# A change to a kernel

A Trainium2 kernel in raw Bass. Each change is traced through the code before it is run; then its result is given, and at the end why.

## The inputs

From the reference program:

~~~python
D_MODEL = 1024
BATCH = 1
SEQ = 256
DEPTH = 1
PLE_DIM = 256
HEAD_DIM = 64
D_MIX = D_MODEL
SB_HEADS = D_MIX // 2 // HEAD_DIM
RET_HEADS = D_MIX // 2 // HEAD_DIM
SB_WIDTH = SB_HEADS * HEAD_DIM
RET_WIDTH = RET_HEADS * HEAD_DIM
D_IN = 3 * SB_WIDTH + 4 * RET_WIDTH
Q_BLOCK = 128
RET_CHUNK = 128
ROPE_BASE = 10000.0
N_EXPERTS = 32
TOP_K = 4
D_EXPERT = D_MODEL
SWIGLU_LIMIT = 7.0
SWIGLU_ALPHA = 1.702
MOE_BLOCK = 128
EPS = 1e-6
DEPTH_2 = 2
CHUNK = 64
N_MIXERS = 2
N_LAYERS_A = (DEPTH_2 + 1) // 2
N_LAYERS_B = DEPTH_2 // 2
SGU_BLOCK = 128
SGU_WIDTH = 2 * D_MODEL
SGU_GROUPS = 16
SGU_GROUP_DIM = SGU_WIDTH // SGU_GROUPS
RWKV_HEAD_DIM = 64
RWKV_HEADS = D_MODEL // RWKV_HEAD_DIM
DECAY_LORA = 64
AAA_LORA = 64
MV_LORA = 32
GATE_LORA = 128
FFN_HIDDEN = 4 * D_MODEL
RMS_EPS = 1e-6
LN_EPS = 1e-5
GN_EPS = 64e-5
_drawn_inputs = setup_inputs
def setup_inputs(seed=0):
    out = dict(first_inputs(seed))
    for name, value in second_inputs(seed + 1).items():
        if name != "x":
            out[name + "_2"] = value
    return out
def setup_inputs(seed=0):
    import zlib
    import numpy as np
    out = dict(_drawn_inputs(seed))
    spreads = {}
    factors = {'sb_q_gain': 3.634,
     'sb_k_gain': 2.885,
     'b_up_gate': 5.627,
     'b_down': 6.476,
     'g_ple_norm': 8.0,
     'sgu_b_in_2': 6.988,
     'sgu_ln_g_2': 5.258,
     'sgu_ln_b_2': 8.0,
     'rwkv_w_lora_a_2': 8.0,
     'rwkv_w_lora_b_2': 8.0,
     'rwkv_a0_2': 7.311,
     'rwkv_k_k_2': 29.043,
     'rwkv_k_a_2': 5.419,
     'rwkv_ln_g_2': 6.317,
     'rwkv_ln_b_2': 28.106}
    for name, (base, spread) in spreads.items():
        noise = np.random.default_rng([zlib.crc32(name.encode()), seed]).standard_normal(out[name].shape)
        drawn = base * np.exp(spread * noise) if base else spread * noise
        out[name] = __import__('jax').numpy.asarray(drawn.astype(out[name].dtype))
    for name, factor in factors.items():
        out[name] = (out[name] * factor).astype(out[name].dtype)
    return out
~~~

## The kernel

This version passes the check below. Parts that the changes do not touch are left out, as marked.

~~~python
from contextlib import ExitStack
import numpy as np
import concourse.bass as bass
from concourse import mybir
F32 = mybir.dt.float32
F32R = mybir.dt.float32r
BF16 = mybir.dt.bfloat16
I32 = mybir.dt.int32
U32 = mybir.dt.uint32
ALU = mybir.AluOpType
ACT = mybir.ActivationFunctionType
AX = mybir.AxisListType
P = 128
T = 256
TC = T // P
D = 1024
KC = D // P
BANK = 512
HD = 64
HEADS = 8
PAIRS = HEADS // 2
HW = HEADS * HD
PLE = 256
EXPERTS = 32
TOPK = 4
CAP = 64
MAX_EXTRA = T * TOPK // (CAP + 1) + 1
# ... lines 28 to 33 stand in the diff
LIST = 192
LIMIT = 7.0
ALPHA = 1.702
EPS = 1e-6
SGU = 2048
GROUPS = 16
FF = 4096
RH = 16
CH = 64
GN_EPS = 64e-5
LN_EPS = 1e-5
MIX_R, MIX_K, MIX_V, MIX_W, MIX_A, MIX_G = range(6)
COLS = {}
for _name, _n in (("g_mix", 8), ("sb_q", 1), ("sb_k", 1), ("g_ffn", 8), ("g_ffn_rows", 8), ("g_ple", 8), ("n_mix0", 8), ("n_mix1", 8), ("n_ffn0", 8),
                  ("n_ffn1", 8), ("b_u", 16), ("mu", 48), ("w0", 8), ("a0", 8), ("k_k", 8), ("k_a", 8),
                  ("r_k", 8)):
    COLS[_name] = sum(_n for _, _n in COLS.values()), _n
NCOLS = sum(_n for _, _n in COLS.values())
ROWS = {}
for _name, _n in (("ret_q", HD), ("ret_k", HD), ("gn_g", HW), ("gn_b", HW),
# ... lines 54 to 60 left out
        self.sem, self.n = sem, 0
# ... lines 62 to 65 left out
class Core:
    def __init__(self, nc, dram, out, ctx):
# ... lines 68 to 73 left out
        self.x = ctx.enter_context(nc.sbuf_tensor("x", [P, TC, D], F32))
        with ExitStack() as rounded:
            self.xT_r = rounded.enter_context(nc.sbuf_tensor("xT_r", [P, KC, T], F32R))
        self.xT = ctx.enter_context(nc.sbuf_tensor("xT", [P, KC, T], F32))
        self.ident = ctx.enter_context(nc.sbuf_tensor("ident", [P, P], F32))
        self.cols = ctx.enter_context(nc.sbuf_tensor("cols", [P, NCOLS], F32))
        self.diag = ctx.enter_context(nc.sbuf_tensor("diag", [P, TC, P], F32))
        self.stat = ctx.enter_context(nc.sbuf_tensor("stat", [P, 8], F32))
        self.banks = ctx.enter_context(nc.psum_tensor("banks", [P, 8, BANK], F32))
        self.dve_chain = Chain(ctx.enter_context(nc.semaphore("dve_chain")))
        self.act_chain = Chain(ctx.enter_context(nc.semaphore("act_chain")))
        self.root = ctx.enter_context(nc.sbuf_tensor("root", [P, 2, RH], F32))
# ... lines 86 to 93 left out
            chain(dve, v.tensor_tensor(t, t, var, ALU.mult))
            chain(dve, v.scalar_tensor_tensor(y if step < 2 else var, t, 1.5, y, ALU.add, ALU.mult))
    def open_experts(self):
        self.experts = es = ExitStack()
        def sb(name, shape, dt=F32):
            return es.enter_context(self.nc.sbuf_tensor(name, shape, dt))
        def sem(name):
            self.expert_semaphores.append(self.nc.alloc_semaphore(name))
            return self.expert_semaphores[-1]
        self.expert_semaphores = []
        self.front = sb("front", [P, FRONT * SLOT])
        self.w_router = sb("w_router_sb", [P, KC, EXPERTS])
        self.b_router = sb("b_router_sb", [P, EXPERTS])
        self.upto = sb("upto", [P, P])
        self.number = sb("number", [P, BLOCKS * 2 * CAP])
        self.expert_no = sb("expert_no", [P, EXPERTS])
        self.extra_col = sb("extra_col", [P, 3])
        self.work_list = sb("work_list", [1, LIST], I32)
        self.y = sb("e_y", [P, BANK])
        self.router_in, self.r_const_in, self.list_in, self.b_down_in = (sem(n) for n in (
# ... lines 114 to 119 stand in the diff
        sp.dma_start(slot or self.slot(UP_SLOT[q]), self.dram["w_up"][bass.ds(e * P, P), q * SLOT:(q + 1) * SLOT]).then_inc(
            landed or self.up_in[q], 16)
    def load_down(self, sp, e, h, slot=None, landed=None):
        sp.dma_start(slot or self.slot(DOWN_SLOT[h]), self.dram["w_down"][bass.ds(e * (2 * P) + h * P, P), :]).then_inc(
            landed or self.down_in[h], 16)
    def load_expert_tables(self, sp):
        d = self.dram
        sp.dma_start(self.w_router[:, :, :], d["w_router"].rearrange("(k p) n -> p k n", p=P)).then_inc(
            self.router_in, 16)
        sp.dma_start(self.b_router[:, :], rows_to_all(self.row("b_router"))).then_inc(self.router_in, 16)
        for tile, name in ((self.upto, "upto"), (self.number, "number"), (self.expert_no, "expert_no"),
                           (self.extra_col, "extra_col")):
            sp.dma_start(tile[:, :], d[name]).then_inc(self.r_const_in, 16)
        for h in range(2):
            sp.dma_start(self.y[CAP * h:CAP * h + EXPERTS, :], d["b_down"][:, h * BANK:(h + 1) * BANK]).then_inc(
                self.b_down_in, 16)
        sp.dma_start(self.work_list[:, :], d["work_list"]).then_inc(self.list_in, 16)
    def open_ring(self, es, slots):
        self.ring = es.enter_context(self.nc.sbuf_tensor(f"ring_{self.stage}", [P, slots * 4096], F32))
    def semaphore(self, name):
        self.stage_semaphores.append(self.nc.alloc_semaphore(f"{name}_{self.stage}"))
        return self.stage_semaphores[-1]
# ... lines 142 to 149 left out
        at = COLS[name][0] + c
        return self.cols[:, at:at + n]
    def row(self, name):
        at, n = ROWS[name]
# ... lines 154 to 156 left out
class Norm:
# ... lines 158 to 205 left out
    def dve_low(self, dve, low, high):
        c = self.core
        for k in range(KC):
            dve.wait_ge(self.by_act, k // 2 * 2 + 2)
            c.nc.vector.scalar_tensor_tensor(low[:, k, :], self._bank(k // 2)[:, (k % 2) * T:(k % 2 + 1) * T],
                                             c.col(self.gain, k), high[:, k, :], ALU.mult,
                                             ALU.subtract).then_inc(self.by_dve, 1)
# ... lines 213 to 217 left out
class Turn:
# ... lines 219 to 239 left out
    def dve_low(self, dve, low, high, k):
        c = self.core
        dve.wait_ge(self.high_done, k // 2 * 2 + 2)
        c.nc.vector.scalar_tensor_tensor(low[:, k, :], self._half_bank(k), c.col(self.gain, k), high[:, k, :], ALU.mult,
                                         ALU.subtract).then_inc(self.low_done, 1)
# ... lines 245 to 258 left out
        ins = nc.tensor.matmul(out, lhs[i], rhs[i], start=start and i == 0, stop=stop and i == n - 1)
    return ins
def mixer_stage(c):
    nc, d = c.nc, c.dram
    SEGS = 7
    SB_Q, SB_K, SB_V, R_Q, R_K, R_V, R_G = range(SEGS)
    ORDER = (SB_Q, SB_K, R_Q, R_K, SB_V, R_V, R_G)
    DIAG = 2 * P + P
    SCALE = HD ** -0.5
    c.next_embedding = EmbeddingWeights(c)
    with ExitStack() as under:
        w_part = [under.enter_context(nc.sbuf_tensor(f"m_w_{n}", [P, KC, BANK], F32R)) for n in ("hi", "lo")]
        x_part = [under.enter_context(nc.sbuf_tensor(f"m_x_{n}", [P, KC, T], F32R)) for n in ("hi", "lo")]
    c.open_experts()
    w_in = d["w_in"].rearrange("(k p) n -> p k n", p=P)
    w_out_rows = d["w_out"].rearrange("(k p) n -> p k n", p=P)
    with ExitStack() as es:
        def sb(name, shape, dt=F32):
            return es.enter_context(nc.sbuf_tensor(f"m_{name}", shape, dt))
        def sem(name):
# ... lines 279 to 287 stand in the diff
        val = sb("val", [P, 2, TC, HW])
        gate = sb("gate", [P, TC, HW])
        squares = sb("squares", [P, TC, HW])
        qkT = c.slot(3).rearrange("p (a i t) -> p a i t", a=4, i=PAIRS)
        decay = sb("decay", [P, HEADS, DIAG])
        angle = sb("angle", [P, 2, TC, HD // 2])
        reduced = sb("reduced", [P, 2, TC, HD // 2])
        table = sb("table", [P, 2, 4, TC, HD // 2])
        sufsum = sb("sufsum", [P, P])
        allneg = sb("allneg", [P, P])
        soft, positive = (c.slot(i)[:, 0:HEADS * DIAG].rearrange("p (h n) -> p h n", h=HEADS) for i in (4, 5))
        rope = [c.slot(4 + i // 2)[:, HEADS * DIAG + i % 2 * BANK:HEADS * DIAG + (i % 2 + 1) * BANK].rearrange(
            "p (c h d) -> p c h d", c=TC, h=HEADS) for i in range(4)]
        ssum = sb("ssum", [P, TC, HEADS])
        gains = sb("gains", [P, 2, HD])
        gain_col = sb("gain_col", [P, 2])
        gn_g = sb("gn_g", [P, HW])
        gn_b = sb("gn_b", [P, HW])
        pos_i = sb("pos_i", [P, TC], I32)
        pos = sb("pos", [P, TC])
        inv_freq = sb("inv_freq", [P, HD // 2])
        turns = sb("turns", [P, TC, HD // 2])
        warm = sb("warm", [P, 1])
        sincos = sb("sincos", [P, 2, TC, HD // 2])
        mean = sb("mean", [P, TC, HEADS])
        out_hi = sb("out_hi", [P, 4, D], F32R)
        scored = qk[:, 0:2, :, :].rearrange("p a c n -> p (a c n)")[:, 0:4 * DIAG].rearrange(
            "p (s i n) -> p s i n", s=2, i=2)
# ... lines 316 to 322 stand in the diff
        rstd, eps_sq = c.stat[:, 0:TC], c.stat[:, TC:2 * TC]
        x_in = [sem(f"x_in{h}") for h in range(2)]
        ident_in, cols_in, small_in, pos_in, freq_in, const_in = (sem(n) for n in (
            "ident_in", "cols_in", "small_in", "pos_in", "freq_in", "const_in"))
        w_piece = [sem(f"w_piece{i}") for i in range(4)]
        w_seg = [sem(f"w_seg{s}") for s in range(SEGS)]
        w_out_in = [sem(f"w_out_in{s}") for s in range(2)]
        turned, x_high, x_low = sem("turned"), sem("x_high"), sem("x_low")
        w_high, w_used = sem("w_high"), sem("w_used")
        w_low = [sem(f"w_low_{by}") for by in ("dve", "pool")]
        rstd_ready, angles_done, sines_done, tables_done = (sem(n) for n in (
            "rstd_ready", "angles_done", "sines_done", "tables_done"))
        allneg_done = sem("allneg_done")
        squared, squares_read, scaled, roped = (sem(n) for n in ("squared", "squares_read", "scaled", "roped"))
        sb_turned, r_turned = sem("sb_turned"), sem("r_turned")
        took_act, took_dve = sem("took_act"), sem("took_dve")
        z_done, z_read, small_exp, ln_done, soft_done, soft_masked = (sem(n) for n in (
            "z_done", "z_read", "small_exp", "ln_done", "soft_done", "soft_masked"))
        arg_done, exp_done, w_masked, y_done, y_taken = (sem(n) for n in (
            "arg_done", "exp_done", "w_masked", "y_done", "y_taken"))
# ... lines 343 to 345 left out
        y_high, y_low, out_high, yb_low = sem("y_high"), sem("y_low"), sem("out_high"), sem("yb_low")
        out_low_dve, out_low_pool = sem("out_low_dve"), sem("out_low_pool")
        r_squared, yb_done, yb_turned, yb_taken, mixed = (sem(n) for n in (
            "r_squared", "yb_done", "yb_turned", "yb_taken", "mixed"))
        X_B, TURN_B, Z_B, Y_B, R_B, BACK_B = 4, 0, 0, 2, 2, 4
        OUT_B = (6, 0)
# ... lines 352 to 357 left out
        with nc.Block() as block:
            @block.sync
            def _(sp):
# ... lines 361 to 366 left out
                def load(at):
                    s = ORDER[at]
                    sp.dma_start(raw[:, at % 2, :, :], w_in[:, :, s * HW:(s + 1) * HW]).then_inc(w_seg[at], 16)
                for i in range(4):
                    s = ORDER[0]
                    sp.dma_start(raw[:, 0, 2 * i:2 * i + 2, :], w_in[:, 2 * i:2 * i + 2, s * HW:(s + 1) * HW]).then_inc(
# ... lines 373 to 377 left out
                sp.dma_start(gn_b[:, :], rows_to_all(c.row("gn_b"))).then_inc(small_in, 16)
                sp.dma_start(sufsum[:, :], d["sufsum"]).then_inc(const_in, 16)
                sp.dma_start(decay[:, :, :], d["decay"].rearrange("p (h n) -> p h n", h=HEADS)).then_inc(const_in, 16)
                for at in range(2, SEGS):
                    for low in w_low:
                        sp.wait_ge(low, (at - 1) * KC // 2)
                    load(at)
                for i in range(2):
                    for low in w_low:
                        sp.wait_ge(low, (SEGS - 1 + i) * KC // 2)
                    sp.dma_start(w_out[i], w_out_rows[:, 4 * i:4 * i + 4, :]).then_inc(w_out_in[i], 16)
                c.load_expert_tables(sp)
                sp.wait_ge(soft_done, PAIRS)
                sp.wait_ge(roped, 2)
                c.load_up(sp, 0, 0)
                sp.wait_ge(arg_done, PAIRS)
                c.load_up(sp, 0, 1)
                sp.wait_ge(w_used, SEGS * KC)
                c.load_up(sp, 0, 2)
                c.load_up(sp, 0, 3)
# ... lines 398 to 403 stand in the diff
                def step(at, k):
                    pe.wait_ge(w_low[k % 2], (at * KC + k) // 2 + 1)
                    for tc in range(TC):
                        for n, (a, b) in enumerate(THREE):
                            ins = nc.tensor.matmul(
                                c.banks[:, proj(at, tc), :], x_part[a][:, k, tc * P:(tc + 1) * P],
                                w_part[b][:, k, :], start=k == 0 and n == 0, stop=k == KC - 1 and n == 2)
                    ins.then_inc(w_used, 1)
                def turn_heads(first, done):
                    for a in range(2):
                        for g in range(2):
                            for i in range(2):
                                p = 2 * g + i
                                for tc in range(TC):
                                    ins = nc.tensor.transpose(
                                        c.banks[:, TURN_B + 2 * a + g, i * T + tc * P:i * T + (tc + 1) * P],
                                        qk[:, first + a, tc, p * P:(p + 1) * P], c.ident[:, :])
                            ins.then_inc(done, 1)
                def scores(bank, keys, queries, p, stop):
                    for cols, rows in ((slice(0, T), slice(0, P)), (slice(T, DIAG), slice(P, T))):
# ... lines 424 to 513 left out
                pe.wait_ge(z_read, PAIRS)
# ... lines 515 to 519 left out
                        if k >= 3:
                            values(k // 2 - 1)
                    step(5, k)
                values(PAIRS - 1)
                pe.wait_ge(roped, 2)
                pe.wait_ge(exp_done, PAIRS)
                pe.wait_ge(y_taken, PAIRS)
                turn_heads(2, r_turned)
                for k in range(KC):
                    if k == 1:
                        pe.wait_ge(took_act, 4)
                        pe.wait_ge(took_dve, 4)
                    if k % 2:
                        retention_scores(k // 2)
                        if k >= 3:
                            retention_values(k // 2 - 1)
                    step(6, k)
                retention_values(PAIRS - 1)
                def project(tc, i, n, terms):
                    for term in terms:
# ... lines 540 to 546 stand in the diff
                def turn_back(tc):
                    pe.wait_ge(yb_done, tc + 1)
                    for p in range(PAIRS):
                        ins = nc.tensor.transpose(c.banks[:, BACK_B + tc, p * P:(p + 1) * P],
                                                  yb[:, tc, p * P:(p + 1) * P], c.ident[:, :])
                    ins.then_inc(yb_turned, 1)
                pe.wait_ge(v_taken, 4)
                pe.wait_ge(y_low, 1)
                pe.wait_ge(out_low_dve, 3)
                pe.wait_ge(out_low_pool, 1)
                project(0, 0, 0, range(3))
                project(0, 0, 1, range(3))
                project(1, 0, 0, range(3))
                project(1, 0, 1, range(2))
                pe.wait_ge(opened, TC)
                turn_back(0)
                project(1, 0, 1, [2])
                turn_back(1)
                pe.wait_ge(out_low_dve, 4)
                pe.wait_ge(out_low_pool, 4)
                for tc in range(TC):
                    pe.wait_ge(yb_taken, tc + 1)
                    project(tc, 1, 0, range(2))
                    pe.wait_ge(yb_low, tc + 1)
                    project(tc, 1, 0, [2]).then_inc(mixed, 1)
                    project(tc, 1, 1, range(3)).then_inc(mixed, 1)
            def out_low_part(eng, vec, i, k, nth, done):
                eng.wait_ge(out_high, nth)
                vec.tensor_tensor(out_part[i][1][:, k, :], w_out[i][:, k, :], out_part[i][0][:, k, :],
                                  ALU.subtract).then_inc(done, 1)
            def low_part(eng, vec, at, k):
                eng.wait_ge(w_high, at * KC + k + 1)
                vec.tensor_tensor(w_part[1][:, k, :], raw[:, at % 2, k, :], w_part[0][:, k, :],
                                  ALU.subtract).then_inc(w_low[k % 2], 1)
# ... lines 581 to 639 left out
            def _(act):
# ... lines 641 to 673 left out
                def take_y(p):
                    act.wait_ge(y_done, p + 1)
                    nc.scalar.activation(yT[:, p, :], c.banks[:, Y_B + p % 2, 0:T], ACT.Copy).then_inc(y_taken, 1)
# ... lines 677 to 719 left out
                log(2)
                log(3)
                high(5, 6, 7)
                high(6, 0)
                take_values(4, 0)
                nc.scalar.activation(warm[:, :], allneg[:, 0:1], ACT.Exp)
                exponent(0)
                high(6, 1, 2)
                exponent(1)
                take_y(0)
                high(6, 3, 4)
                exponent(2)
                take_y(1)
                high(6, 5, 6)
                exponent(3)
                take_y(2)
                high(6, 7)
                take_y(3)
                take_values(5, 1)
# ... lines 739 to 745 stand in the diff
                act.wait_ge(w_out_in[1], 16)
                act.wait_ge(roped, 2)
                act.wait_ge(arg_done, PAIRS)
                for k, decayed in ((3, 0), (0, 2), (1, 3), (2, 4)):
                    if decayed:
                        act.wait_ge(s_decayed, decayed)
                    nc.scalar.activation(out_part[1][0][:, k, :], w_out[1][:, k, :], ACT.Copy).then_inc(out_high, 1)
                act.wait_ge(w_used, SEGS * KC)
                for tc in range(TC):
                    nc.scalar.activation(gate[:, tc, :], c.banks[:, proj(6, tc), :], ACT.Silu,
                                         scale=rstd[:, tc:tc + 1]).then_inc(opened, 1)
                act.wait_ge(r_done, PAIRS)
                act.wait_ge(squares_read, 4)
# ... lines 759 to 765 stand in the diff
            def _(dve):
                chain, vec = c.dve_chain, nc.vector
                def low(at, *ks):
                    for k in ks:
                        low_part(dve, vec, at, k)
                def by_head(x):
                    return x.rearrange("p c (h d) -> p (c h) d", h=HEADS)
                def spread(x):
                    return x.rearrange("p c h -> p (c h)").unsqueeze(2).to_broadcast([P, TC * HEADS, HD])
                def normed(at):
                    dve.wait_ge(squared, at + 1)
                    if at:
                        dve.wait_ge(scaled, at)
                    vec.tensor_reduce(ssum[:, :, :].rearrange("p c h -> p (c h)"), by_head(squares[:, :, :]), AX.X,
                                      ALU.add).then_inc(squares_read, 1)
                    dve.wait_ge(squares_read, at + 1)
                    last = vec.scalar_tensor_tensor(ssum[:, :, :], ssum[:, :, :], 1.0 / HD,
                                                    eps_sq.unsqueeze(2).to_broadcast([P, TC, HEADS]), ALU.mult, ALU.add)
                    c.dve_rstd(dve, last, ssum[:, :, :].rearrange("p c h -> p (c h)"))
# ... lines 785 to 792 left out
                def soften(p):
# ... lines 794 to 796 left out
                    vec.scalar_tensor_tensor(soft[:, s, :], positive[:, s, :], 2.0, z, ALU.mult, ALU.subtract).then_inc(
# ... lines 798 to 802 left out
                def turn_positions(a):
# ... lines 804 to 812 left out
                    vec.tensor_tensor(v[:, :, :, 0, :], rope[0], rope[1], ALU.subtract)
# ... lines 814 to 848 left out
                for k in range(KC):
                    dve.wait_ge(x_high, k // 2 * 2 + 2)
                    vec.scalar_tensor_tensor(x_part[1][:, k, :], c.banks[:, X_B + k // 2, (k % 2) * T:(k % 2 + 1) * T],
                                             c.col("g_mix", k), x_part[0][:, k, :], ALU.mult,
                                             ALU.subtract).then_inc(x_low, 1)
# ... lines 854 to 889 left out
                softened(1)
                low(5, 4)
                softened(2)
                softened(3)
                low(5, 6)
                turn_positions(0)
                low(6, 0)
                turn_positions(1)
                low(6, 2, 4, 6)
                dve.wait_ge(v_taken, 4)
                chain(dve, vec.tensor_reduce(mean[:, :, :].rearrange("p c h -> p (c h)"), by_head(val[:, 1, :, :]), AX.X,
                                             ALU.add))
                vec.tensor_scalar(mean[:, :, :], mean[:, :, :], -1.0 / HD, None, ALU.mult).then_inc(mean_ready, 1)
                take_turned(2, 1, r_turned, (1.0, SCALE))
                take_turned(2, 3, r_turned, (1.0, SCALE))
                for p in range(PAIRS):
                    dve.wait_ge(s_done, p + 1)
                    if p >= 2:
                        dve.wait_ge(r_done, p - 1)
                    vec.tensor_tensor(scored[:, p % 2, :, :], pair_of_banks(Z_B), decay[:, 2 * p:2 * p + 2, :],
# ... lines 910 to 916 stand in the diff
                        out_low_part(dve, vec, 0, 3, 4, out_low_dve)
                    if p == 3:
                        out_low_part(dve, vec, 1, 2, 8, out_low_dve)
                dve.wait_ge(r_squared, 1)
                var = ssum[:, :, :].rearrange("p c h -> p (c h)")
                chain(dve, vec.tensor_reduce(var, by_head(squares[:, :, :]), AX.X, ALU.add))
                c.dve_rstd(dve, vec.tensor_scalar(var, var, 1.0 / HD, EPS, ALU.mult, ALU.add), var)
                for tc in range(TC):
                    chain(dve, vec.tensor_tensor(yb[:, tc, :].rearrange("p (h d) -> p h d", h=HEADS),
                                                 c.banks[:, R_B + tc, :].rearrange("p (h d) -> p h d", h=HEADS),
                                                 ssum[:, tc, :].unsqueeze(2).to_broadcast([P, HEADS, HD]), ALU.mult))
                    dve.wait_ge(gate_ready, tc + 1)
                    chain(dve, vec.tensor_tensor(yb[:, tc, :], yb[:, tc, :], gate[:, tc, :], ALU.mult))
                    vec.tensor_tensor(yb[:, tc, :], yb[:, tc, :], bias[:, tc, :], ALU.add).then_inc(yb_done, 1)
# ... lines 931 to 938 stand in the diff
                        v = c.x[:, tc, n * BANK:(n + 1) * BANK]
                        vec.tensor_tensor(v, v, c.banks[:, OUT_B[tc] + n, :], ALU.add)
def expert_stage(c):
    nc = c.nc
    E, E3 = EXPERTS, EXPERTS * (BLOCKS - 1)
    COUNT, EXPERT_AT, BLOCK_AT = 0, 64, 128
    with c.experts, ExitStack() as es:
        def sb(name, shape, dt=F32):
            return es.enter_context(nc.sbuf_tensor(name, shape, dt))
        def sem(name):
            return c.semaphore(name)
# ... lines 950 to 958 stand in the diff
        ones = sb("ones", [P, P])
        nothing = sb("nothing", [1, BANK], BF16)
        logits = sb("logits", [P, TC, E])
        top = sb("top", [P, TC, 8])
        top_i = sb("top_i", [P, TC, 8], U32)
        top_f = sb("top_f", [P, TC, 8])
        neg_max = sb("neg_max", [P, TC])
        gate = sb("gate", [P, TC, TOPK])
        gate_sum = sb("gate_sum", [P, TC])
        hit = sb("hit", [P, 2, TC, TOPK, E])
        gates = sb("gates", [P, TC, E])
        chosen = sb("chosen", [P, TC, BLOCKS - 1, E], BF16)
        ones16, upto16 = sb("ones16", [P, P], BF16), sb("upto16", [P, P], BF16)
        pairs, stacked = sb("pairs", [P, 2 * E]), sb("stacked", [P, E])
        warm = sb("warm", [P, 1])
        rank = sb("rank", [P, TC, E])
        spreadT = sb("spreadT", [2 * CAP, T])
        flag = sb("flag", [E3, 1])
        place = sb("place", [E3, 1])
# ... lines 978 to 1016 left out
        def lap_and_slot(load):
            if load == RING:
                return 0, SPARE
            return divmod(load - (load > RING), RING)
# ... lines 1021 to 1030 left out
        with nc.Block() as block:
            @block.sync
            def _(sp):
                def load(e, n, at):
                    if n < UPS:
                        c.load_up(sp, e, n, slots[at], landed[at])
                    else:
                        c.load_down(sp, e, n - UPS, slots[at], landed[at])
                def item(n, one):
                    for s in range(FRONT):
                        flat = FRONT * one + s
                        if not isinstance(n, int) or flat > RING:
                            back = RING if not isinstance(n, int) or flat > 2 * RING else RING + 1
                            ago, last = divmod(s - back, FRONT)
                            if last < UPS:
                                sp.wait_ge(up_used, n * (3 * UPS) + ((one + ago) * UPS + last + 1))
                            else:
                                sp.wait_ge(down_used, n * (3 * DOWNS) + ((one + ago) * DOWNS + last + 1 - UPS))
                        if flat == RING:
# ... lines 1050 to 1056 stand in the diff
                        if s < UPS:
                            sp.wait_ge(up_used, i * UPS + (s + 1 - UPS))
                        else:
                            sp.wait_ge(down_used, i * DOWNS + (s - UPS + 1 - DOWNS))
                        load(e, s, lap_and_slot(FRONT * (E - 1) + s)[1])
                sp.dma_start(chooser[:, :], c.dram["chooser"]).then_inc(chooser_in, 16)
                for i in range(3):
                    sp.dma_start(bias[i * E:(i + 1) * E, :], c.dram["b_up"]).then_inc(bias_in, 16)
                for one in range(1, 7):
                    item(0, one)
                with sp.Fori(1, (E - 5) // 3) as n:
                    for one in (4, 5, 6):
                        item(n, one)
                items = count(sp)
                with sp.Fori(E - 1, items) as i:
                    late_item(i, listed_at(sp, i + EXPERT_AT, E - 1))
                sp.wait_ge(down_used, DOWNS * (E - 1))
                c.next_embedding.load(sp)
            @block.gpsimd
            def _(pool):
# ... lines 1077 to 1099 left out
                for tc in range(TC):
                    pool.wait_ge(first_part, tc + 1)
                    nc.gpsimd.tensor_tensor(rest[:, tc, :], rest[:, tc, :], parts[:, 0, tc, :],
                                            ALU.subtract).then_inc(rest_done, 1)
                for tc in range(TC):
                    pool.wait_ge(second_part, tc + 1)
                    nc.gpsimd.tensor_tensor(parts[:, 2, tc, :], rest[:, tc, :], parts[:, 1, tc, :],
                                            ALU.subtract).then_inc(third_part, 1)
            @block.tensor
            def _(pe):
# ... lines 1110 to 1169 left out
                def weights(i, n):
                    one = i[1] if isinstance(i, tuple) else i if isinstance(i, int) else E - 1
                    lap, at = lap_and_slot(FRONT * one + n)
                    if isinstance(i, tuple):
                        pe.wait_ge(landed[at], i[0] * 32 + 16 * (lap + 1))
                    elif isinstance(i, int):
                        pe.wait_ge(landed[at], 16 * (lap + 1))
                    else:
                        pe.wait_ge(landed[at], i * 16 + 16 * (lap + 1 - (E - 1)))
                    return slots[at]
# ... lines 1180 to 1346 left out
            def _(dve):
                chain, v = c.dve_chain, nc.vector
                def rest_of_bias(i):
                    dve.wait_ge(bias_split, i + 1)
                    at = slice(0, (2 - i) * E)
                    v.tensor_tensor(bias[at, :], bias[at, :], bias_part[at, :], ALU.subtract).then_inc(bias_rest, 1)
# ... lines 1353 to 1484 left out
def embedding_stage(c):
# ... lines 1486 to 1490 left out
    with ExitStack() as es:
        def sb(name, shape, dt=F32):
            return es.enter_context(nc.sbuf_tensor(f"p_{name}", shape, dt))
        def sem(name):
            return c.semaphore(f"p_{name}")
# ... lines 1496 to 1508 left out
        def low(eng, vec, k):
            eng.wait_ge(w_high, k + 1)
            vec.tensor_tensor(w_part[1][:, k, :], w_raw[:, k, :], w_part[0][:, k, :], ALU.subtract).then_inc(
# ... lines 1512 to 1577 left out
def gating_stage(c):
    nc, d = c.nc, c.dram
    NB = SGU // BANK
    FK = SGU // P
# ... lines 1582 to 1585 left out
    with ExitStack() as es:
        def sem(name):
            return c.semaphore(name)
        def sb(name, shape, dt=F32):
            return es.enter_context(nc.sbuf_tensor(name, shape, dt))
# ... lines 1591 to 1598 left out
        y_part = [es.enter_context(nc.sbuf_tensor(f"g_y_{n}", [P, FK, T], F32R)) for n in ("hi", "lo")]
# ... lines 1600 to 1632 left out
        u_ready, s_done, y_ready, y_high, y_low = (sem(n) for n in (
            "u_ready", "gs_done", "g_y_ready", "g_y_high", "g_y_low"))
        with nc.Block() as block:
            @block.sync
            def _(sp):
# ... lines 1638 to 1660 left out
                sp.wait_ge(y_low, GROUPS // 2)
                c.next_ffn.load2(sp, 1, 1)
            @block.tensor
            def _(pe):
# ... lines 1665 to 1711 left out
                for f in range(FK):
# ... lines 1713 to 1717 left out
                    pe.wait_ge(y_low, f // 2 + 1)
                    for tc in range(TC):
                        for h in range(2):
                            for n, (a, b) in enumerate(THREE):
                                ins = nc.tensor.matmul(
                                    c.banks[:, 2 * tc + h, :], y_part[a][:, f, tc * P:(tc + 1) * P],
# ... lines 1724 to 1730 left out
            def _(act):
# ... lines 1732 to 1782 left out
                def high_y(b):
                    act.wait_ge(y_ready, b + 1)
                    nc.scalar.activation(y_part[0][:, 2 * b:2 * b + 2, :], uT[:, 2 * b:2 * b + 2, :],
                                         ACT.Copy).then_inc(y_high, 1)
# ... lines 1787 to 1797 left out
            def _(pool):
                c.clear_spent()
                def low(j, k):
                    pool.wait_ge(w_high, KC * j + k + 1)
                    nc.gpsimd.tensor_tensor(w_part[1][:, k, :], raw[j % 2][:, k * BANK:(k + 1) * BANK],
                                            w_part[0][:, k, :], ALU.subtract).then_inc(w_low[1], 1)
# ... lines 1804 to 1812 left out
                for f in range(1, FK, 2):
                    pool.wait_ge(w_high, OUT0 + f + 1)
                    nc.gpsimd.tensor_tensor(out_place(1, f), out_raw(f), out_place(0, f), ALU.subtract).then_inc(
                        w_low[1], 1)
            @block.vector
            def _(dve):
                chain, v = c.dve_chain, nc.vector
                def low(j, first=0, last=KC):
                    for k in range(first, last, 2):
                        dve.wait_ge(w_high, KC * j + k + 1)
                        v.tensor_tensor(w_part[1][:, k, :], raw[j % 2][:, k * BANK:(k + 1) * BANK],
                                        w_part[0][:, k, :], ALU.subtract).then_inc(w_low[0], 1)
# ... lines 1825 to 1878 left out
                def low_out(f):
                    dve.wait_ge(w_high, OUT0 + f + 1)
                    v.tensor_tensor(out_place(1, f), out_raw(f), out_place(0, f), ALU.subtract).then_inc(
# ... lines 1882 to 1890 left out
                def low_y(b):
                    dve.wait_ge(y_high, b + 1)
                    at = slice(2 * b, 2 * b + 2)
                    v.tensor_tensor(y_part[1][:, at, :], uT[:, at, :], y_part[0][:, at, :], ALU.subtract).then_inc(
                        y_low, 1)
# ... lines 1896 to 1919 left out
class EmbeddingWeights:
    def __init__(self, core):
        nc, d = core.nc, core.dram
        self.semaphores = []
        def sem(name):
            self.semaphores.append(nc.alloc_semaphore(f"p_{name}"))
            return self.semaphores[-1]
        with ExitStack() as es:
            es.enter_context(nc.sbuf_tensor("p_below_weights", [P, SLOT], F32))
            self.w_raw = es.enter_context(nc.sbuf_tensor("p_w_raw", [P, KC, D], F32))
            self.w_proj = es.enter_context(nc.sbuf_tensor("p_w_proj", [P, PLE // P, D], F32))
            self.pT = es.enter_context(nc.sbuf_tensor("p_pT", [P, PLE // P, T], F32))
# ... lines 1932 to 1944 left out
class GatingWeights:
    def __init__(self, core):
        nc = core.nc
        self.semaphores = []
        def sem(name):
            self.semaphores.append(nc.alloc_semaphore(f"g_{name}"))
            return self.semaphores[-1]
        with ExitStack() as es:
            es.enter_context(nc.sbuf_tensor("g_below_ring", [P, 4 * 4096], F32))
            ring = es.enter_context(nc.sbuf_tensor("g_ring", [P, 2 * 4096], F32))
# ... lines 1955 to 1958 left out
        to = self.raw[0].rearrange("p (k n) -> p k n", k=KC)
# ... lines 1960 to 1964 left out
class FeedForwardWeights:
    def __init__(self, core, layer, offset):
        nc, d = core.nc, core.dram
        self.semaphores = []
        def sem(name):
            self.semaphores.append(nc.alloc_semaphore(f"f{layer}_{name}"))
            return self.semaphores[-1]
        with ExitStack() as es:
            if offset:
                es.enter_context(nc.sbuf_tensor(f"f{layer}_below_ring", [P, offset], F32))
            ring = es.enter_context(nc.sbuf_tensor(f"f{layer}_ring", [P, 4 * 4096], F32))
# ... lines 1976 to 1991 left out
def ffn_stage(c, layer):
# ... lines 1993 to 1997 left out
    with ExitStack() as es:
        def sb(name, shape, dt=F32):
            return es.enter_context(nc.sbuf_tensor(f"f{layer}_{name}", shape, dt))
        def sem(name):
            return c.semaphore(f"f{layer}_{name}")
# ... lines 2003 to 2035 left out
        with nc.Block() as block:
# ... lines 2037 to 2127 left out
            def _(dve):
                vec = nc.vector
                def low1(s, count, j):
                    dve.wait_ge(w1_high, count)
                    vec.tensor_tensor(w1_lo[:, j, :, :], w1_raw[s][:, :, j * P:(j + 1) * P], w1_hi[:, j, :, :],
                                      ALU.subtract).then_inc(w1_low, 1)
                def low2(s, count, j):
                    dve.wait_ge(w2_high, count)
                    vec.tensor_tensor(w2_lo[:, j, :], w2_raw[s][:, j, :], w2_hi[:, j, :],
                                      ALU.subtract).then_inc(w2_low, 1)
# ... lines 2138 to 2146 left out
                def body(i, s, last):
# ... lines 2148 to 2152 left out
                    def work(j):
# ... lines 2154 to 2157 left out
                        vec.tensor_tensor(h_lo[:, j, :], square[:, j, :], h_hi[:, j, :], ALU.subtract).then_inc(
# ... lines 2159 to 2177 left out
def rwkv_stage(c):
# ... lines 2179 to 2188 left out
    with ExitStack() as es:
        def sb(name, shape, dt=F32):
            return es.enter_context(nc.sbuf_tensor(f"w_{name}", shape, dt))
        def sem(name):
            return c.semaphore(f"w_{name}")
        rounded = {}
        with ExitStack() as under:
            for i, n, used in ((0, 4, True), (4, 6, False), (10, 2, True), (12, 1, False), (13, 1, True), (14, 1, False),
                               (15, 1, True), (16, 3, False), (19, 1, True)):
                tile = under.enter_context(nc.sbuf_tensor(f"w_rounded_{i}", [P, n * UNIT], F32R))
                if used:
                    rounded[i] = tile
        with ExitStack() as under:
            w_v_raw = under.enter_context(nc.sbuf_tensor("w_v_raw", [P, 4 * UNIT], F32))
# ... lines 2203 to 2211 left out
        def flat(x):
# ... lines 2213 to 2232 left out
        xv_hi, xv_lo = c.xT_r, rounded[13][:, :].rearrange("p (k t) -> p k t", k=KC)
# ... lines 2234 to 2261 left out
        addend, centred, y_squared, yT = tok(1), tok(5), tok(8), feat(7)
# ... lines 2263 to 2312 left out
        SA_B, Y_B, ST_B = 0, (4, 5, 2, 3), 6
# ... lines 2314 to 2320 left out
        with nc.Block() as block:
            @block.sync
            def _(sp):
# ... lines 2324 to 2327 left out
                def load_half(dst, i, half, landed):
                    at = slice(half * BANK, (half + 1) * BANK)
                    sp.dma_start(dst[:, :, at], d["w_rkv"][i * D:(i + 1) * D, at].rearrange(
                        "(k p) n -> p k n", p=P)).then_inc(landed[half], 16)
# ... lines 2332 to 2374 left out
            def _(pool):
# ... lines 2376 to 2378 left out
                nc.gpsimd.memset(flat(keep).rearrange("p (n t) -> p n t", t=CH)[:, :, 0:1], 0.0).then_inc(keep_ready, 1)
# ... lines 2380 to 2417 left out
            def _(pe):
# ... lines 2419 to 2520 left out
                for n in range(0, GRAMS, 2):
# ... lines 2522 to 2525 left out
                    elif n < 8:
# ... lines 2527 to 2679 left out
                def project(tc):
# ... lines 2681 to 2687 left out
                    for i in range(2):
                        matmuls(nc, c.banks[:, Y_B[2 * tc + i], :],
                                [yT[:, q, tc * P:(tc + 1) * P] for q in range(KC)],
# ... lines 2691 to 2720 left out
            def _(act):
# ... lines 2722 to 2818 left out
                for i in range(4):
# ... lines 2820 to 2824 left out
                    nc.scalar.activation(yT[:, q:q + 4, tc * P:(tc + 1) * P],
# ... lines 2826 to 2828 left out
            def _(dve):
# ... lines 2830 to 2842 left out
                for q in range(KC + 1):
                    if q < KC:
                        vec.tensor_tensor(xx[:, q, 1:T], c.xT[:, q, 0:T - 1], c.xT[:, q, 1:T],
                                          ALU.subtract).then_inc(shifted, 1)
# ... lines 2847 to 2860 left out
                vec.tensor_tensor_scan(flat(run), flat(keep), flat(sig), 0.0, ALU.mult, ALU.add).then_inc(run_ready, 1)
# ... lines 2862 to 2903 left out
                def low_v(half, q):
                    dve.wait_ge(wv_high, 4 * half + q // 2 + 1)
                    at = w_v[:, q:q + 2, half * BANK:(half + 1) * BANK]
                    vec.tensor_tensor(w_v_lo[:, q:q + 2, half * BANK:(half + 1) * BANK], at,
                                      w_v_hi[half][q // 4][:, q % 4:q % 4 + 2, :], ALU.subtract).then_inc(wv_low, 1)
# ... lines 2909 to 2911 left out
                vec.tensor_tensor(xv_lo, xs[MIX_V], xv_hi[:, :, :], ALU.subtract).then_inc(xv_low_done, 1)
# ... lines 2913 to 2970 left out
                def centre(tc):
                    mu, y3 = moments[:, 2 * tc, :], centred[:, tc, :].rearrange("p (h n) -> p h n", h=RH)
                    for i in range(2):
                        hs = slice(i, RH, 2)
                        last = vec.tensor_tensor(y3[:, hs, :], by_head(c.banks[:, Y_B[2 * tc + i], :]),
                                                 mu[:, hs].unsqueeze(2).to_broadcast([P, 8, HD]), ALU.subtract)
# ... lines 2977 to 3008 left out
def finish_stage(c):
    nc, d = c.nc, c.dram
    with ExitStack() as es:
        gain = es.enter_context(nc.sbuf_tensor("final_gain", [P, D], F32))
        y = es.enter_context(nc.sbuf_tensor("y_out", [P, TC, D], F32))
        gain_in = c.semaphore("gain_in")
        y_ready = c.semaphore("y_ready")
# ... lines 3016 to 3119 left out
~~~

## The check

Each version is built for the chip and then run in the instruction-level simulator with its race detector on. The run must end, and the outputs must be finite and agree with the reference within bounds. A version can fail by a data race, a semaphore race, a deadlock, NaN or inf, wrong values, a read of memory that it has not written, or a refusal by the build. The simulator fills memory that was never written with NaN and refuses most reads of bytes that still belong to an earlier tile. The race detector takes semaphore waits and drains, with what follows from them, as order. Queue order serves between TensorE's matmuls and transposes, except in the row-tile case below; on another engine it does not order a compute instruction's write after an earlier compute instruction's read, whatever the distance. It also counts as data races, when nothing orders them, two engines on one PSUM bank and 32-partition quadrant, reads included; two matmuls from different row tiles of one tiling mode into one bank and quadrant; and two Pool instructions in which different Q7 cores both read or both write the same 16 partitions, the cores being counted from each operand's start partition. A wait on an engine's compute instruction covers its earlier compute instructions. Most reads of SBUF or PSUM bytes last written under another tensor's name are refused, padding included.

## Change 1, to the kernel above

~~~diff
--- before.py
+++ after.py
@@ -28,6 +28,8 @@
 BLOCKS = T // CAP
 UPS, DOWNS, SLOT = 4, 2, 4096
 FRONT = UPS + DOWNS
+EARLY = 2
+MORE_SLOT = 2, 3, 1, 0
 UP_SLOT, DOWN_SLOT = (5, 4, 1, 2), (3, 0)
 RING = FRONT + 3
 SPARE = RING
@@ -114,6 +116,7 @@
             "router_in", "r_const_in", "list_in", "b_down_in"))
         self.up_in = [sem(f"up_in{q}") for q in range(UPS)]
         self.down_in = [sem(f"down_in{h}") for h in range(DOWNS)]
+        self.early_in = [sem(f"early_in{q}") for q in range(EARLY)]
     def slot(self, i):
         return self.front[:, i * SLOT:(i + 1) * SLOT]
     def load_up(self, sp, e, q, slot=None, landed=None):
@@ -279,9 +282,7 @@
             return c.semaphore(f"m_{name}")
         with ExitStack() as under:
             raw_r = under.enter_context(nc.sbuf_tensor("m_raw_r", [P, 2, KC * BANK], F32R))
-            under.enter_context(nc.sbuf_tensor("m_below_val", [P, 4 * TC * HW], F32))
-            val_r = under.enter_context(nc.sbuf_tensor("m_val_r", [P, 2, PAIRS, T], F32R))
-            under.enter_context(nc.sbuf_tensor("m_below_decay", [P, 2 * TC * HW], F32))
+            early_slots = under.enter_context(nc.sbuf_tensor("m_early_slots", [P, 2 * SLOT], F32))
             decay_r = under.enter_context(nc.sbuf_tensor("m_decay_r", [P, 4, D], F32R))
         raw = sb("raw", [P, 2, KC, BANK])
         qk = sb("qk", [P, 4, TC, HW])
@@ -316,7 +317,7 @@
         weight = scored
         yb, bias = qk[:, 2, :, :], qk[:, 3, :, :]
         yT = c.xT[:, :, :]
-        y_part = [(c.xT_r[:, PAIRS:2 * PAIRS, :], c.xT_r[:, 0:PAIRS, :]), (val_r[:, 0, :, :], val_r[:, 1, :, :])]
+        y_part = c.xT_r[:, PAIRS:2 * PAIRS, :], c.xT_r[:, 0:PAIRS, :]
         out_part = [(hi[:, :, :], raw_r[:, s, :].rearrange("p (k n) -> p k n", k=4)) for hi, s in (
             (out_hi, 1), (decay_r, 0))]
         w_out = [raw[:, s, :, :].rearrange("p k n -> p (k n)").rearrange("p (k n) -> p k n", k=4) for s in (1, 0)]
@@ -398,6 +399,9 @@
                 c.load_down(sp, 0, 1)
                 sp.wait_ge(s_done, PAIRS)
                 c.load_down(sp, 0, 0)
+                sp.wait_ge(yb_turned, TC)
+                for q in range(EARLY):
+                    c.load_up(sp, 1, q, early_slots[:, q * SLOT:(q + 1) * SLOT], c.early_in[q])
             @block.tensor
             def _(pe):
                 qT, kT, rqT, rkT = (qkT[:, i, :, :] for i in range(4))
@@ -540,7 +544,7 @@
                         a, b = THREE[term]
                         for k in range(4):
                             ins = nc.tensor.matmul(
-                                c.banks[:, OUT_B[tc] + n, :], y_part[i][a][:, k, tc * P:(tc + 1) * P],
+                                c.banks[:, OUT_B[tc] + n, :], y_part[a][:, k, tc * P:(tc + 1) * P],
                                 out_part[i][b][:, k, n * BANK:(n + 1) * BANK], start=i == 0 and term == 0 and k == 0,
                                 stop=i == 1 and term == 2 and k == 3)
                     return ins
@@ -739,7 +743,7 @@
                 take_turned(2, 0, r_turned, (1.0, SCALE))
                 take_turned(2, 2, r_turned, (1.0, SCALE))
                 act.wait_ge(y_taken, PAIRS)
-                nc.scalar.activation(y_part[0][0], yT[:, 0:PAIRS, :], ACT.Copy).then_inc(y_high, 1)
+                nc.scalar.activation(y_part[0], yT[:, 0:PAIRS, :], ACT.Copy).then_inc(y_high, 1)
                 act.wait_ge(w_out_in[0], 16)
                 for k in range(4):
                     nc.scalar.activation(out_part[0][0][:, k, :], w_out[0][:, k, :], ACT.Copy).then_inc(out_high, 1)
@@ -759,7 +763,7 @@
                 nc.scalar.activation(squares[:, :, :], c.banks[:, R_B:R_B + TC, :], ACT.Square).then_inc(r_squared, 1)
                 for tc in range(TC):
                     act.wait_ge(yb_turned, tc + 1)
-                    nc.scalar.activation(y_part[1][0][:, :, tc * P:(tc + 1) * P],
+                    nc.scalar.activation(y_part[0][:, :, tc * P:(tc + 1) * P],
                                          c.banks[:, BACK_B + tc, :].rearrange("p (a t) -> p a t", a=PAIRS),
                                          ACT.Copy).then_inc(yb_taken, 1)
             @block.vector
@@ -910,7 +914,7 @@
                                       ALU.mult).then_inc(s_decayed, 1)
                     if p == 0:
                         dve.wait_ge(y_high, 1)
-                        vec.tensor_tensor(y_part[0][1], yT[:, 0:PAIRS, :], y_part[0][0], ALU.subtract).then_inc(y_low, 1)
+                        vec.tensor_tensor(y_part[1], yT[:, 0:PAIRS, :], y_part[0], ALU.subtract).then_inc(y_low, 1)
                         out_low_part(dve, vec, 0, 0, 1, out_low_dve)
                     if p == 1:
                         out_low_part(dve, vec, 0, 2, 3, out_low_dve)
@@ -931,8 +935,8 @@
                 for tc in range(TC):
                     dve.wait_ge(yb_taken, tc + 1)
                     at = slice(tc * P, (tc + 1) * P)
-                    vec.tensor_tensor(y_part[1][1][:, :, at], c.banks[:, BACK_B + tc, :].rearrange("p (a t) -> p a t", a=PAIRS),
-                                      y_part[1][0][:, :, at], ALU.subtract).then_inc(yb_low, 1)
+                    vec.tensor_tensor(y_part[1][:, :, at], c.banks[:, BACK_B + tc, :].rearrange("p (a t) -> p a t", a=PAIRS),
+                                      y_part[0][:, :, at], ALU.subtract).then_inc(yb_low, 1)
                 for tc in range(TC):
                     for n in range(2):
                         dve.wait_ge(mixed, 2 * tc + n + 1)
@@ -950,9 +954,8 @@
         c.stage_semaphores += c.expert_semaphores
         y, number, work_list = c.y, c.number, c.work_list
         more = sb("more_slots", [P, (SPARE + 1 - FRONT) * SLOT])
-        slots = [c.slot(i) for i in UP_SLOT + DOWN_SLOT] + [more[:, i * SLOT:(i + 1) * SLOT]
-                                                              for i in range(SPARE + 1 - FRONT)]
-        landed = c.up_in + c.down_in + [sem(f"slot_in{i}") for i in range(FRONT, SPARE + 1)]
+        slots = [c.slot(i) for i in UP_SLOT + DOWN_SLOT] + [more[:, i * SLOT:(i + 1) * SLOT] for i in MORE_SLOT]
+        landed = c.up_in + c.down_in + c.early_in + [sem(f"slot_in{i}") for i in range(FRONT + EARLY, SPARE + 1)]
         squares = slots[RING - 1][:, 0:TC * D].rearrange("p (c n) -> p c n", c=TC)
         rest = c.xT[:, :, :].rearrange("p k t -> p (k t)").rearrange("p (c n) -> p c n", c=TC)
         parts = sb("parts", [P, 3, TC, D], BF16)
@@ -1050,7 +1053,7 @@
                             load(one, s, SPARE)
                             sp.wait_ge(root_done, 1)
                             load(one, s - 1, RING - 1)
-                        elif flat != RING - 1:
+                        elif flat >= FRONT + EARLY and flat != RING - 1:
                             load(n * 3 + one, s, lap_and_slot(flat)[1])
                 def late_item(i, e):
                     for s in range(FRONT):
~~~

### Trace

**Step 1. The hunks.**
1. `EARLY = 2`, `MORE_SLOT = 2, 3, 1, 0`.
2. New semaphores `early_in[0..1]`.
3. `m_below_val`, `m_val_r`, `m_below_decay` are replaced by `m_early_slots` [P, 8192] F32 after `m_raw_r`.
4. `y_part` becomes one pair in `c.xT_r` for both projection halves.
5. SP waits `yb_turned >= TC`, then loads up pieces 0, 1 of expert 1 into `early_slots`.
6. `project` reads `y_part[a]` for i = 0 and 1.
7. ACT first copy: rename.
8. ACT `yb` copy writes `xT_r[:, 4:8]`.
9. DVE `y_low`: rename.
10. DVE `yb_low` writes `xT_r[:, 0:4]`.
11. `slots[6..9]` = `more` 2, 3, 1, 0; `landed[6..7]` = `early_in`.
12. `item` skips flats 6 and 7.

**Step 2. Layout, in floats from the base B after `open_experts`.** The `under` tensors are freed, so `raw` starts at B.
- `raw` 0..8192, `qk` 8192..12288 (4·2·512), `val` 12288..14336, `gate` 14336..15360, `squares` 15360..16384, `decay` from 16384.
- Old: 8192 + 4096 + 2048 + 2048 = 16384, and `val_r` lay on `val`. New: 8192 + 8192 = 16384. `decay_r` keeps its place.
- `early_slots` covers `qk`, `val`, `gate`, `squares`. Piece 0 is all of `qk`, which holds `scored`, `weight`, `yb`, `bias`. Piece 1 is `val`, `gate`, `squares`.
- In `expert_stage`, `more` is the first tensor, [P, 4·4096], at B. `more` 2 = 8192..12288 and `more` 3 = 12288..16384. So `slots[6]`, `slots[7]` sit on the same bytes as the two early pieces. The addresses agree.

**Step 3. Are all readers of those bytes done before the early DMAs?** SP waits `yb_turned >= 2`, incremented by the last transpose of `turn_back(1)`.
- `yb` (qk[2]) is read by those transposes. Matmuls complete in program order, so both `turn_back` calls and all earlier PE reads (`weight`, `val` in `retention_values`, `turn_heads`) are finished.
- `turn_back(1)` waits `yb_done >= 2`, the DVE add that reads `bias[:, 1]`. A wait on it covers earlier DVE work: the `gate` multiply, the reduce of `squares`, the reduce of `val`, the writes of `scored`.
- ACT: the write of `squares` is covered by `dve.wait_ge(r_squared, 1)`, which also covers ACT's earlier writes of `gate` and `val`. After it ACT only runs the `yb_taken` copies, PSUM to `xT_r`.
- Pool: lines 581 to 639 are left out. `gate_ready` is waited by DVE for both tc before `yb_done`.
- - After `yb_turned` reaches 2, DVE touches PSUM, `xT_r` and `c.x`; PE reads `xT_r`, `raw_r`, `decay_r`. None lies in 8192..16384.
The printed lines order the overwrite.

**Step 4. Reuse of `xT_r` for the second half.** PE order: `project(0,0,0)`, `(0,0,1)`, `(1,0,0)`, `(1,0,1,[0,1])`, `turn_back(0)`, `project(1,0,1,[2])`, `turn_back(1)`.
- ACT tc = 0 waits `yb_turned >= 1` and writes `xT_r[:, 4:8, 0:128]`. All i = 0 reads of columns 0:128 precede `turn_back(0)`. The matmuls still pending, `project(1,0,1,[2])`, read columns 128:256 only. The ranges are disjoint.
- ACT tc = 1 waits `yb_turned >= 2`; `project(1,0,1,[2])` precedes `turn_back(1)`.
- DVE's `y_low` read of `y_part[0]`: PE waited `y_low >= 1` before the projections, so it precedes ACT's overwrite through `yb_turned`.
- DVE's write of `y_part[1][:, :, at]` waits `yb_taken >= tc+1`, which follows `yb_turned >= tc+1`. Covered the same way.
- PE i = 1: terms 0, 1 wait `yb_taken`, term 2 waits `yb_low`. If a term 0 or 1 read the low part it would have failed against `val_r` too; the waits pair hi with `yb_taken` and lo with `yb_low` unchanged, and `THREE` is not printed.
- Name: written and read as `xT_r`, F32R on both sides. `yT = c.xT` aliases `xT_r`; the first-half handling is unchanged apart from the rename. `take_y` reads are over before `y_high`.
No race and no value change in the projection.

**Step 5. Semaphore counts in the ring.** `lap_and_slot(6)` = (0, 6), `lap_and_slot(7)` = (0, 7). `weights(1, 0)` waits `landed[6] >= 16`, that is `early_in[0]`, raised once by the mixer DMA. Next use of slot 6: flat 16 gives divmod(15, 9) = (1, 6), wait 32, one further load. Counts match the old scheme, since the skipped load is replaced one for one.
- The skip: `flat >= 8 and flat != 8`. For static `item(0, 1)`: flats 6, 7 skipped, 8 and 9 handled by the `RING` branch, 10 and 11 loaded. In the `Fori`, `one` is 4..6, flat 24..41, nothing skipped.
- `early_in` is in `expert_semaphores`, joined to `stage_semaphores` in the expert stage, so it outlives the mixer like `up_in`.
- Semaphore total grows by two during the mixer and is unchanged later; the full count cannot be formed from the printed lines.
No deadlock and no shared count.

**Step 6. The permuted slots 8 and 9.** `slots[8]` = `more` 1 (raw[1], 4096..8192), `slots[9]` = `more` 0. `squares = slots[RING-1]` is written in the expert stage under `more_slots` before it is read, and loads into slots 8, 9 happen inside the expert stage as loads into `more` did before. The permutation is used consistently by SP and PE through `slots`.

**Step 7. Under which name are slots 6 and 7 written and read?**
- Write: `c.load_up(sp, 1, q, early_slots[:, q*SLOT:(q+1)*SLOT], c.early_in[q])`, tensor `m_early_slots`.
- Read: `weights(1, 0)` returns `slots[6]` = `more[:, 2*SLOT:3*SLOT]`, tensor `more_slots`, allocated by `sb("more_slots", ...)` in the expert stage.
- Between the two nothing writes those bytes as `more_slots`: hunk 12 removed the loads of flats 6 and 7, and the next load into slot 6 (flat 16) waits on `up_used` for that very piece.
- - The check states that most reads of bytes last written under another tensor's name are refused.
- Does the passing code contradict this? Expert 0's pieces go to `c.front`, one handle for both stages. `EmbeddingWeights`, `GatingWeights` and `FeedForwardWeights` keep the handle they load through (`self.w_raw`, `self.raw`), and `val_r`, `decay_r`, `raw_r` are each written and read through their own name. No printed line shows a cross-name read that passes. Here the writer's handle is local to `mixer_stage` and is not carried over.
- The PE lines that consume `weights` (1180 onward) are left out, but the returned operand is the `more_slots` slice.
So the first up matmul of expert 1 reads bytes last written as `m_early_slots`, on every schedule.

**Step 8. Weighing.** The mixer changes close on `yb_turned` and the chain behind it (steps 3, 4); the only open point is the unprinted Pool block, a possible race. The ring counts agree. The cross-name read of step 7 is certain: expert 1 is always processed, and slot 6 holds no write under `more_slots` at that time. The forecast is a refused read of memory still belonging to another tensor, at expert 1's first up-projection.

Verdict before the run: it reads memory that it has not written, or goes out of bounds (chance of passing: 17 in 100).

### Result

The version read memory that it had not written, or went out of bounds.

~~~text
RuntimeError: Attempt to read data for sbuf tensor more_slots (id: 58) accessed memory that's potentially conflicting with
  - m_early_slots (line 285, 
~~~

## Trying a fix

Step 7 found this fault: the refused reader `more_slots` (id 58) is its expert-stage operand, and `m_early_slots`, line 285 of the changed file, its mixer-stage writer. The message is cut after that line number. Slots 6 and 7 need the writer's handle.

~~~diff
--- before.py
+++ after.py
@@ -283,5 +283,5 @@
         with ExitStack() as under:
             raw_r = under.enter_context(nc.sbuf_tensor("m_raw_r", [P, 2, KC * BANK], F32R))
-            early_slots = under.enter_context(nc.sbuf_tensor("m_early_slots", [P, 2 * SLOT], F32))
+            early_slots = c.early_slots = under.enter_context(nc.sbuf_tensor("m_early_slots", [P, 2 * SLOT], F32))
             decay_r = under.enter_context(nc.sbuf_tensor("m_decay_r", [P, 4, D], F32R))
         raw = sb("raw", [P, 2, KC, BANK])
@@ -955,5 +955,7 @@
         y, number, work_list = c.y, c.number, c.work_list
         more = sb("more_slots", [P, (SPARE + 1 - FRONT) * SLOT])
-        slots = [c.slot(i) for i in UP_SLOT + DOWN_SLOT] + [more[:, i * SLOT:(i + 1) * SLOT] for i in MORE_SLOT]
+        slots = [c.slot(i) for i in UP_SLOT + DOWN_SLOT]
+        slots += [c.early_slots[:, i * SLOT:(i + 1) * SLOT] for i in range(EARLY)]
+        slots += [more[:, i * SLOT:(i + 1) * SLOT] for i in MORE_SLOT[EARLY:]]
         landed = c.up_in + c.down_in + c.early_in + [sem(f"slot_in{i}") for i in range(FRONT + EARLY, SPARE + 1)]
         squares = slots[RING - 1][:, 0:TC * D].rearrange("p (c n) -> p c n", c=TC)
~~~

Early loads, later ring loads and reads of slots 6 and 7 now all use `m_early_slots`; slots 8 and 9 stay in `more_slots`, whose full allocation still reserves the bytes. Addresses, space and semaphore counts do not move. What remains is a second fault behind the refusal: a left-out use of `more`. That seems unlikely, so a pass is expected. Chance of passing: 84 in 100.

The patched version passed the check.

The run confirms that one shared handle ends the refusal, and no second fault showed. It does not test the `xT_r` reuse or the Pool accesses alone, and the patched version was not run on a chip. The patch only quiets the check: addresses, waits and counts stay the same. It gives up none of the early loads; the first two entries of `MORE_SLOT`, the values 2 and 3, are now unused.

## Why change 1 failed

The deciding rule comes from the check: most reads of SBUF or PSUM bytes last written under another tensor's name are refused, and this matmul's read was. Before the change, the loads of flats 6 and 7 in `item` wrote these slots through `slots`, the same list that `weights` reads, so writer and reader shared a name.

By the printed code only the checker objects: the addresses coincide and `pe.wait_ge(landed[at], 16 * (lap + 1))` on `early_in` orders the read after the DMA. A chip run: not run.

The trace in hindsight. The forecast was right, and step 7 decided it. Step 2's layout rested on the printed allocation lines of the mixer and the expert stage; its sums recount (8192 + 8192 = 16384) and the message bears out the overlap. Step 3 rested on the left-out Pool block, steps 4 and 7 on the unprinted `THREE` and PE lines, and step 6 on the left-out uses of `squares`. The patched version keeps the same `yb_turned` wait and the same `xT_r` reuse, and the race detector reported no race there, so the possible Pool race of step 8 did not show.

To carry over. Where two tensors share bytes, as when a load is moved into an earlier stage, check that each read goes through the tensor name under which those bytes were last written; matching addresses and a correct semaphore wait do not satisfy the check's rule on names.
